# Hybrid mLSTM and gated-MLP layer followed by a top-4 mixture of experts

A Trainium2 kernel in raw Bass, and a series of changes to it. Each change is traced through the code, then its result is given.

The kernel normalises 512 tokens in four chunks of 128, forms mLSTM and gated-MLP branches by projecting with weight groups in `W[0]`, projects the result and adds the residual. A router then picks four of 32 experts per token and builds index tables, and gpsimd gathers blocks of rows from `hsrow`, while the tensor, scalar and vector engines run each block with weights that the sync engine streams into `W[0]` and `W[1]`. Block results are scattered into `yrow`, which is first cleared from `yzero`, or added into `hres`. At the end sync loads `yrow` into `yfin` and `hres` into `hfin`, and the vector engine sums, adds and normalises them. The engines are ordered against each other by explicit semaphores; some of them are counted twice, such as `s_tile[c]` (the load of `x`, then of `hfin`) and `s_grp`, reused as `f_rows`.

## The inputs

The reference program's inputs, by name, type and shape:

~~~text
x: float32 [1, 512, 1024]
norm1_gain: float32 [1, 1024]
w_in: float32 [1, 1024, 3080]
conv_qk: float32 [1, 4, 1024]
b_igate: float32 [1, 4]
b_fgate: float32 [1, 4]
mlstm_norm_gain: float32 [1, 4, 128]
gmlp_ln_gain: float32 [1, 512]
w_spatial: float32 [1, 4, 128, 128]
b_spatial: float32 [1, 4, 128]
gmlp_out_gain: float32 [1, 512]
w_out: float32 [1, 1024, 1024]
norm2_gain: float32 [1, 1024]
w_router: float32 [1, 1024, 32]
b_router: float32 [1, 32]
w_up: float32 [1, 32, 1024, 2048]
b_up: float32 [1, 32, 2048]
w_down: float32 [1, 32, 1024, 1024]
b_down: float32 [1, 32, 1024]
final_gain: float32 [1024]
~~~

## The kernel

This version passes the check below. Parts that the changes do not touch are left out, as marked.

~~~python
import concourse.bass as bass
from concourse import mybir
from contextlib import ExitStack
f32 = mybir.dt.float32
f16 = mybir.dt.float16
i32 = mybir.dt.int32
u32 = mybir.dt.uint32
ALU = mybir.AluOpType
ACT = mybir.ActivationFunctionType
AXX = mybir.AxisListType.X
P = 128
T = 512
D = 1024
NT = T // P
NK = D // P
H = 4
HD = 128
DH = H * HD
NE = 32
TOPK = 4
BT = 32
NBMAX = T * TOPK // BT + NE
NROW = (T + BT) * H
YROW = (T * TOPK + BT) * H
QC = D // H
LIMIT = 7.0
ALPHA = 1.702
EPS = 1e-6
BIG = 3.0e38
def hybrid_layer(nc, x, norm1_gain, w_in, conv_qk, b_igate, b_fgate, mlstm_norm_gain, gmlp_ln_gain,
# ... lines 31 to 33 left out
    with ctx:
        def sb(name, shape, dt=f32):
            return ctx.enter_context(nc.sbuf_tensor(name, shape, dt))
        def sem(name):
            return ctx.enter_context(nc.semaphore(name))
        def sems(name, n):
            return [sem(f"{name}{i}") for i in range(n)]
        hres = nc.dram_tensor("hres", (NROW, QC), f32, kind="Internal").ap()
        hsrow = nc.dram_tensor("hsrow", (NROW, QC), f32, kind="Internal").ap()
        yrow = nc.dram_tensor("yrow", (YROW, QC), f32, kind="Internal").ap()
        WSZ = 24576
        W = [sb("W0", [P, WSZ]), sb("W1", [P, WSZ])]
        UPH = NK * 2 * 512
        PIECE = 4096
        def up(par):
            return W[par][:, 0:2 * UPH].rearrange("p (k g h c) -> p k g h c", k=NK, g=2, h=2)
        def down(par):
            return W[par][:, 2 * UPH:3 * UPH].rearrange("p (k n) -> p k n", k=NK)
# ... lines 52 to 62 left out
        def m(n):
            off[0] += n
            return misc[:, off[0] - n:off[0]]
# ... lines 66 to 87 left out
        R = W[1]
        xnT = R[:, 0:4096].rearrange("p (k t) -> p k t", k=NK)
        HT = R[:, 0:2048].rearrange("p (b k t) -> p b k t", b=2, k=NK)
        HS = R[:, 2048:4096].rearrange("p (b n) -> p b n", b=2)
        qkpre = R[:, 4096:8216].rearrange("p (f t) -> p f t", f=8)
        WT = R[:, 4096:6144].rearrange("p (c n) -> p c n", c=NT)
# ... lines 94 to 100 left out
        G = R[:, 18456:24576]
        xin = G[:, 0:4096].rearrange("p (c n) -> p c n", c=NT)
        cm = [G[0:H, 768 * i:768 * (i + 1)].rearrange("p (c t) -> p c t", c=NT) for i in range(2)]
        Q = G[:, 1536:2048]
# ... lines 105 to 107 left out
        AT = G[:, 0:1024].rearrange("p (b n) -> p b n", b=2)
        n2row = G[:, 0:1024]
        ND = G[:, 1024:1540].rearrange("p (h d) -> p h d", h=H)
# ... lines 111 to 117 left out
        fold4 = G[:, 5424:5432]
        yzero = G[:, 5480:5608]
        sel = G[0:H, 5608:6120].rearrange("p (h t) -> p h t", h=H)
        grp = [W[0][:, 4096 * i:4096 * (i + 1)].rearrange("p (k n) -> p k n", k=NK) for i in range(6)]
        VG, VGG, QG, KG, UG, OG = range(6)
        wo = W[0][:, UPH:2 * UPH].rearrange("p (k n) -> p k n", k=NK)
        S = W[0][:, 2 * UPH:3 * UPH]
# ... lines 125 to 129 left out
        rows_src = ug[0:60, 1, 0:P]
        yfin = W[0][:, 0:16384].rearrange("p (c n) -> p c n", c=NT)
        hfin = W[0][:, 16384:20480].rearrange("p (c n) -> p c n", c=NT)
        grow, sqf, st_f = W[0][:, 20480:21504], W[0][:, 21504:22528], W[0][:, 22528:22532]
        off[0] = 8216
        def r(n):
            off[0] += n
            return R[:, off[0] - n:off[0]]
# ... lines 138 to 143 left out
        OH = r(512).rearrange("p (c k e) -> p c k e", c=NT, k=TOPK)
        OHD = r(512).rearrange("p (c k e) -> p c k e", c=NT, k=TOPK)
# ... lines 146 to 182 left out
        B = [ctx.enter_context(nc.psum_tensor(f"B{i}", [P, 512], f32)) for i in range(8)]
        s_tile = sems("s_tile", NT)
        s_late_e, s_before, s_place, s_atp, s_order = (sem("s_late_e"), sem("s_before"), sem("s_place"), sem("s_atp"),
                                                       sem("s_order"))
# ... lines 187 to 190 left out
        s_wo, s_xres = sem("s_wo"), sem("s_xres")
        s_const, s_gpart, s_gparte = sem("s_const"), sem("s_gpart"), sem("s_gparte")
        s_xsq, s_xs, s_xT, s_xTe = sem("s_xsq"), sem("s_xs"), sem("s_xT"), sem("s_xTe")
        s_rT, s_rTe = sem("s_rT"), sem("s_rTe")
# ... lines 195 to 197 left out
        s_proj, s_pev = sem("s_proj"), sem("s_pev")
        s_conv, s_sig, s_qk = sem("s_conv"), sem("s_sig"), sem("s_qk")
        s_vnm, s_vsq, s_vh = sem("s_vnm"), sem("s_vsq"), sem("s_vh")
        s_wspT, s_wspe, s_wspm = sem("s_wspT"), sem("s_wspe"), sem("s_wspm")
        s_sp, s_hg, s_hsq, s_hgr = sem("s_sp"), sem("s_hg"), sem("s_hsq"), sem("s_hgr")
        s_nm, s_s, s_k = sem("s_nm"), sem("s_s"), sem("s_k")
        s_at, s_e, s_wt, s_kw = sem("s_at"), sem("s_e"), sem("s_wt"), sem("s_kw")
        s_p, s_nd = sem("s_p"), sem("s_nd")
        s_xc, s_lsq, s_hm = sem("s_xc"), sem("s_lsq"), sem("s_hm")
        s_hT, s_hTe, s_out, s_h, s_h2, s_hs = (sem("s_hT"), sem("s_hTe"), sem("s_out"), sem("s_h"), sem("s_h2"),
                                              sem("s_hs"))
        s_nT, s_nTe, s_lg, s_lge = sem("s_nT"), sem("s_nTe"), sem("s_lg"), sem("s_lge")
        s_rowst = sems("s_rowst", NT)
        s_trash = sem("s_trash")
        s_rc, s_v8, s_ex = sem("s_rc"), sem("s_v8"), sem("s_ex")
        s_mk, s_cnt, s_nbb, s_bb, s_ug, s_tabs, s_tab = (sem("s_mk"), sem("s_cnt"), sem("s_nbb"), sem("s_bb"),
                                                                sem("s_ug"), sem("s_tabs"), sem("s_tab"))
        s_w = [sems(f"s_w{par}_", 6) for par in range(2)]
        s_yclear = sem("s_yclear")
        f_rows = s_grp[0:NT]
        s_n2row, s_ytab = sem("s_n2row"), sem("s_ytab")
        s_bu, s_bd = sems("s_bu", 2), sems("s_bd", 2)
        s_bz, s_buc, s_bdc = sem("s_bz"), sem("s_buc"), sem("s_bdc")
        m_xg, m_xT = sem("m_xg"), sem("m_xT")
        m_u = sems("m_u", 4)
        m_z, m_gl, m_sg, m_lc, m_t, m_act, m_aT = (sem(n) for n in ("m_z", "m_gl", "m_sg", "m_lc", "m_t", "m_act",
                                                                   "m_aT"))
        m_yh = sem("m_yh")
        m_y, m_yb, m_ys, m_sc, m_is, m_ig = sem("m_y"), sem("m_yb"), sem("m_ys"), sem("m_sc"), sem("m_is"), sem("m_ig")
        f_sq, f_out, f_sum = sem("f_sq"), sem("f_out"), sem("f_sum")
        f_ready, f_y, f_r = sem("f_ready"), sem("f_y"), sem("f_r")
        s_xr, s_vr, s_hsr, s_lr, s_hr = sem("s_xr"), sem("s_vr"), sem("s_hsr"), sem("s_lr"), sem("s_hr")
        ch = {n: sem(f"chain_{n}") for n in ("dve", "pool", "act")}
        def chained(eng, name):
            n = [0]
            def link(ins):
                n[0] += 1
                ins.then_inc(ch[name], 1)
                eng.wait_ge(ch[name], n[0])
            return link
        def wcols(c0):
            return w_in[0, :, c0:c0 + 512].rearrange("(k p) n -> p k n", p=P)
        AHEAD = 2
        def load_piece(eng, par, n, e):
            to = W[par][:, PIECE * n:PIECE * (n + 1)]
            if n < 4:
                src = w_up[0, e].rearrange("e (m p r) n -> (e p) m (r n)", m=4, p=P)[:, n]
            else:
                src = w_down[0, e].rearrange("e (m p r) n -> (e p) m (r n)", m=2, p=P)[:, n - 4]
            eng.dma_start(to, src).then_inc(s_w[par][n], 16)
        def load_bias_up(eng, par, e):
            src = b_up[0, e].rearrange("e (a j c) -> (e j) a c", j=H, c=128)
            eng.dma_start(bias_up[par][0:P:BT, :].rearrange("p (a c) -> p a c", c=128), src).then_inc(s_bu[par], 16)
        def load_bias_dn(eng, par, e):
            src = b_down[0, e].rearrange("e (j c) -> (e j) c", j=H)
            eng.dma_start(bias_dn[par][0:P:BT, :], src).then_inc(s_bd[par], 16)
        block = ctx.enter_context(nc.Block())
        @block.sync
        def _(sp):
            def load_x(c):
                sp.dma_start(xin[:, c, :], x[0, P * c:P * (c + 1), :]).then_inc(s_tile[c], 16)
            def load_group(slot, c0):
                sp.dma_start(grp[slot], wcols(c0)).then_inc(s_grp[slot], 16)
            load_x(0)
            load_x(1)
            load_group(VG, 1024)
            load_x(2)
            load_x(3)
            load_group(QG, 0)
            sp.wait_ge(s_const, 6)
            sp.dma_start(wg[:, :, 0:8], w_in[0, :, 2048:2056].rearrange("(k p) n -> p k n", p=P)).then_inc(s_wg, 16)
            for slot, c0 in ((KG, 512), (OG, 1536), (VGG, 2568), (UG, 2056)):
                load_group(slot, c0)
            sp.wait_ge(s_proj, 12)
            sp.dma_start(wo, w_out[0].rearrange("(k p) n -> p k n", p=P)).then_inc(s_wo, 16)
            sp.dma_start(yrow[0:T * TOPK * H, :].rearrange("(p r) (a n) -> p (r a) n", p=P, n=128),
                         yzero.unsqueeze(1).broadcast_to([P, T * TOPK * H * 2 // P, 128])).then_inc(s_yclear, 16)
            sp.wait_ge(s_wt, NT)
            sp.dma_start(n2row, norm2_gain.broadcast_to([P, D])).then_inc(s_n2row, 16)
            sp.wait_ge(s_proj, 24)
            for c in range(NT):
                sp.dma_start(xres[:, c, :], x[0, P * c:P * (c + 1), :]).then_inc(s_xres, 16)
            def first(par, n):
                load_piece(sp, par, n, slice(par, par + 1))
            first(0, 0)
            first(0, 1)
            sp.wait_ge(s_p, NT * H)
            sp.wait_ge(s_hm, NT)
            sp.wait_ge(s_hg, NT)
            first(1, 1)
            for c in range(NT):
                if c == NT - 2:
                    sp.wait_ge(s_hTe, 2 * NT)
                    first(0, 5)
                if c == NT - 1:
# ... lines 293 to 295 left out
                    for par in range(2):
                        load_bias_up(sp, par, slice(par, par + 1))
                        load_bias_dn(sp, par, slice(par, par + 1))
                sp.wait_ge(s_hs, c + 1)
                rows = slice(P * H * c, P * H * (c + 1))
                sp.dma_start(hres[rows, :].rearrange("(p j) n -> p (j n)", j=H), xres[:, c, :]).then_inc(s_rowst[c], 16)
                sp.dma_start(hsrow[rows, :].rearrange("(p j) n -> p (j n)", j=H), HS[:, c % 2, :])\
                    .then_inc(s_rowst[c], 16)
            first(0, 3)
# ... lines 305 to 314 left out
            first(1, 3)
            with sp.Fori(1, NE // 2) as i:
                for par in range(2):
                    e = bass.ts(sp.value_load(order_tab[0:1, bass.ts(2 * i + par, 1)], min_val=0, max_val=NE - 1), 1)
                    done = sp.value_load(base_tab[0:1, bass.ts(2 * i + (par - 1), 1)], min_val=1, max_val=NBMAX - 1)
                    for n in range(6):
                        sp.wait_ge((*m_u, m_yh, m_y)[n], done)
                        sp.nop(nofuse=True)
                        if n == 1:
                            sp.wait_ge(m_z, done)
                            sp.nop(nofuse=True)
                            load_bias_up(sp, par, e)
                        if n == 4:
                            sp.wait_ge(m_ys, done)
                            sp.nop(nofuse=True)
                            load_bias_dn(sp, par, e)
                        if n >= AHEAD:
                            sp.wait_ge(s_w[par][n - AHEAD], 16 * i + 16)
                        load_piece(sp, par, n, e)
            done = sp.value_load(base_tab[0:1, NE - 1:NE], min_val=NE - 1, max_val=NBMAX - 2)
            plain = sp.value_load(base_tab[0:1, NE - 2:NE - 1], min_val=NE - 2, max_val=NBMAX - 3)
            sp.wait_ge(m_u[3], done)
            sp.nop(nofuse=True)
            sp.wait_ge(m_sc, 16 * plain)
            sp.nop(nofuse=True)
            for c in range(NT):
                rows = slice(P * H * TOPK * c, P * H * TOPK * (c + 1))
                sp.dma_start(yfin[:, c, :], yrow[rows, :].rearrange("(p r) n -> p (r n)", r=H * TOPK))\
                    .then_inc(f_rows[c], 16)
            sp.wait_ge(m_y, done)
            sp.nop(nofuse=True)
            sp.dma_start(grow, final_gain.rearrange("(a n) -> a n", a=1).broadcast_to([P, D])).then_inc(s_late, 16)
            sp.wait_ge(f_ready, 1)
            for c in range(NT):
                rows = slice(P * H * c, P * H * (c + 1))
                sp.dma_start(hfin[:, c, :], hres[rows, :].rearrange("(p j) n -> p (j n)", j=H)).then_inc(s_tile[c], 16)
            for c in range(NT):
                sp.wait_ge(f_y, c + 1)
                sp.dma_start(out[0, P * c:P * (c + 1), :], hfin[:, c, :]).then_inc(f_out, 16)
            sp.wait_ge(f_out, 16 * NT)
        @block.gpsimd
        def _(pool):
            link = chained(pool, "pool")
            link(pool.memset(half[:], -0.5))
            link(pool.memset(ident[:], 0.0))
            pool.affine_select(out=ident[:], in_=ident[:], compare_op=ALU.not_equal, fill=1.0, base=0,
                               pattern=[[-1, P]], channel_multiplier=1).then_inc(s_const, 1)
            pool.memset(wg, 0.0).then_inc(s_const, 1)
            pool.memset(yzero, 0.0).then_inc(s_const, 1)
            link(pool.memset(tri, 1.0))
            pool.affine_select(out=tri, in_=tri, compare_op=ALU.is_ge, fill=0.0, base=0,
                               pattern=[[1, P]], channel_multiplier=-1).then_inc(s_const, 1)
            link(pool.memset(maskneg, 0.0))
            pool.affine_select(out=maskneg, in_=maskneg, compare_op=ALU.is_ge, fill=-BIG, base=0,
                               pattern=[[1, P]], channel_multiplier=-1).then_inc(s_const, 1)
            link(pool.memset(sel, 0.0))
            pool.affine_select(out=sel, in_=sel, compare_op=ALU.not_equal, fill=1.0, base=0,
                               pattern=[[-1, H], [0, P]], channel_multiplier=1).then_inc(s_const, 1)
            def rstd(col, n, done):
                link(pool.tensor_scalar(col, col, 1.0 / n, EPS, ALU.mult, ALU.add))
                pool.tensor_tensor(col, col, half[:, 0:col.shape[1]], ALU.pow).then_inc(done, 1)
            for c in range(NT):
                pool.wait_ge(s_xsq, c + 1)
                rstd(st[:, c:c + 1], D, s_xr)
            pool.wait_ge(s_wspe, 1)
            pool.affine_select(out=wspT.rearrange("p (g t) -> p g t", g=H), in_=wspT.rearrange("p (g t) -> p g t", g=H),
                               compare_op=ALU.is_ge, fill=0.0, base=0,
                               pattern=[[0, H], [1, P]], channel_multiplier=-1).then_inc(s_wspm, 1)
            def heads(c):
                pool.wait_ge(s_lsq, H * (c + 1))
                rstd(st[:, 24:28], HD, s_lr)
            def gate_in(c):
                pool.wait_ge(s_vsq, c + 1)
                rstd(st[:, 16 + c:17 + c], DH, s_vr)
            def gate_out(c):
                pool.wait_ge(s_hsq, c + 1)
                rstd(st[:, 20 + c:21 + c], DH, s_hsr)
# ... lines 392 to 398 left out
            pool.iota(iota_i, pattern=[[1, NBMAX]], base=0, channel_multiplier=0).then_inc(s_rc, 1)
            pool.iota(tokm_i, pattern=[[TOPK * P, NT], [1, TOPK]], base=-TOPK * T, channel_multiplier=TOPK)\
                .then_inc(s_rc, 1)
            pool.iota(part_i[:, 0:1], pattern=[[0, 1]], base=0, channel_multiplier=1).then_inc(s_rc, 1)
# ... lines 403 to 421 left out
            pool.wait_ge(s_tab, 1)
            total = pool.value_load(base_tab[0:1, NE:NE + 1], min_val=NE, max_val=NBMAX - 1)
            add_from = pool.value_load(base_tab[0:1, NE - 2:NE - 1], min_val=NE - 2, max_val=NBMAX - 3)
            def gather(g):
                pool.tensor_copy(idx_g[:], idx_tab[:, bass.ts(g, 1)]).then_inc(m_ig, 1)
                pool.wait_ge(m_ig, g + 1)
                pool.nop(nofuse=True)
                pool.indirect_dma_start(out=xg, out_offset=None, in_=hsrow,
                                        in_offset=bass.IndirectOffsetOnAxis(ap=idx_g[:, 0:1], axis=0))\
                    .then_inc(m_xg, 16)
            def scatter(g):
                pool.tensor_copy(idx_s[:], idx_y[:, bass.ts(g, 1)]).then_inc(m_is, 1)
                pool.wait_ge(m_is, g + 1)
                pool.wait_ge(m_ys, g + 1)
                pool.nop(nofuse=True)
                pool.indirect_dma_start(out=yrow, out_offset=bass.IndirectOffsetOnAxis(ap=idx_s[:, 0:1], axis=0),
                                        in_=ysb, in_offset=None).then_inc(m_sc, 16)
            def scatter_add(g):
                pool.tensor_copy(idx_s[:], idx_tab[:, bass.ts(g, 1)]).then_inc(m_is, 1)
                pool.wait_ge(m_is, g + 1)
                pool.wait_ge(m_ys, g + 1)
                pool.nop(nofuse=True)
                pool.indirect_dma_start(out=hres, out_offset=bass.IndirectOffsetOnAxis(ap=idx_s[:, 0:1], axis=0),
                                        in_=ysb, in_offset=None, compute_op=ALU.add).then_inc(m_sc, 16)
            gather(0)
            pool.wait_ge(m_xT, 1)
            gather(1)
            pool.wait_ge(m_xT, 2)
            gather(2)
            pool.wait_ge(m_xT, 3)
            gather(3)
            pool.wait_ge(s_ytab, 1)
            pool.wait_ge(s_yclear, 16)
            scatter(0)
            with pool.Fori(4, add_from + 3) as g:
                pool.wait_ge(m_xT, g)
                pool.nop(nofuse=True)
                gather(g)
                pool.wait_ge(m_sc, 16 * (g - 3))
                pool.nop(nofuse=True)
                scatter(g - 3)
            with pool.If_lt(pool.to_reg(add_from + 2), pool.to_reg(total)):
                with pool.Fori(add_from + 3, total + 1) as g:
                    pool.wait_ge(m_xT, g)
                    pool.nop(nofuse=True)
                    gather(g)
                    pool.wait_ge(m_sc, 16 * (g - 3))
                    pool.nop(nofuse=True)
                    scatter_add(g - 3)
            for back in (2, 1):
                g = pool.value_load(base_tab[0:1, NE + back:NE + back + 1], min_val=NE - back, max_val=NBMAX - 1 - back)
                pool.wait_ge(m_sc, 16 * g)
                pool.nop(nofuse=True)
                scatter_add(g)
            pool.wait_ge(m_sc, 16 * total)
            pool.nop(nofuse=True)
            pool.wait_ge(m_xg, 16 * total + 16)
            pool.nop(nofuse=True)
            pool.memset(idx_s[:], 0).then_inc(f_ready, 1)
            for c in range(NT):
                pool.wait_ge(f_sq, c + 1)
                rstd(st_f[:, c:c + 1], D, f_r)
        @block.scalar
        def _(act):
            link = chained(act, "act")
            rows = rows_src
            for r0, n, src in ((0, 8, norm1_gain[0].rearrange("(k p) -> k p", p=P)), (8, 4, mlstm_norm_gain[0]),
                               (12, 4, gmlp_out_gain[0].rearrange("(k p) -> k p", p=P)),
                               (16, 8, norm2_gain[0].rearrange("(k p) -> k p", p=P)),
                               (24, 32, conv_qk[0].rearrange("j (f p) -> (j f) p", p=P)), (56, 4, b_spatial[0])):
                act.dma_start(rows[r0:r0 + n, :], src).then_inc(s_rows, 16)
            for c in range(NT):
                act.wait_ge(s_tile[c], 16)
                act.activation(qkT[:, 2 * c:2 * c + 2, :], xin[:, c, :].rearrange("p (a n) -> p a n", a=2), ACT.Square,
                               accum_out=st[:, c:c + 1]).then_inc(s_xsq, 1)
# ... lines 497 to 523 left out
            def sigmoid_o(c):
                act.wait_ge(s_proj, 13 + c)
                act.activation(osig[:, c, :], B[c % 2][:], ACT.Sigmoid).then_inc(s_pev, 1)
            def gelu_vg(c):
                act.wait_ge(s_proj, 17 + 2 * c)
                act.activation(vg[:, c, :], B[0][:], ACT.Gelu_apprx_tanh, accum_out=st[:, 8 + c:9 + c])\
                    .then_inc(s_pev, 1)
            def gelu_u(c):
                act.wait_ge(s_proj, 18 + 2 * c)
                act.activation(ug[:, c, :], B[1][:], ACT.Gelu_apprx_tanh).then_inc(s_pev, 1)
            def after_squares():
                if squares[0]:
                    act.wait_ge(*squares[0])
            squares = [None]
            def squares_vg(c):
                act.wait_ge(s_vnm, c + 1)
                after_squares()
                act.activation(vsqj, vg[:, c, :], ACT.Square, bias=st[:, 12 + c:13 + c],
                               accum_out=st[:, 16 + c:17 + c]).then_inc(s_vsq, 1)
                squares[0] = (s_vsq, c + 1)
            def squares_gating(c):
                act.wait_ge(s_hg, c + 1)
                after_squares()
                act.activation(vsqj, hcat[:, c, DH:D], ACT.Square, accum_out=st[:, 20 + c:21 + c]).then_inc(s_hsq, 1)
                squares[0] = (s_hsq, c + 1)
# ... lines 549 to 556 left out
            def squares_heads(c):
                act.wait_ge(s_xc, c + 1)
                after_squares()
                for h in range(H):
                    act.activation(vsqj[:, HD * h:HD * (h + 1)], hcat[:, c, HD * h:HD * (h + 1)], ACT.Square,
                                   accum_out=st[:, 24 + h:25 + h]).then_inc(s_lsq, 1)
                squares[0] = (s_lsq, H * (c + 1))
            def squares_h(c):
                act.wait_ge(s_h, 2 * (c + 1))
                if c >= 1:
                    act.wait_ge(s_h2, c)
                act.activation(sq1k, xres[:, c, :], ACT.Square, accum_out=st[:, 40 + c:41 + c]).then_inc(s_h2, 1)
# ... lines 569 to 586 left out
            act.wait_ge(s_tab, 1)
            total = act.value_load(base_tab[0:1, NE:NE + 1], min_val=NE, max_val=NBMAX - 1)
            with act.Fori(0, total) as g:
                act.wait_ge(m_gl, g + 1)
                act.activation(sg, z[:, 0:256], ACT.Sigmoid, scale=ALPHA).then_inc(m_sg, 1)
# ... lines 592 to 597 left out
        def _(dve):
            link = chained(dve, "dve")
            V = nc.vector
            V.memset(qkpre[:, :, 0:3], 0.0)
            link(V.memset(vaug[:, :, :, HD:HD + 1], 1.0))
            def x_norm(c):
                dve.wait_ge(s_xr, c + 1)
                V.tensor_scalar(xin[:, c, :], xin[:, c, :], st[:, c:c + 1], None, ALU.mult).then_inc(s_xs, 1)
# ... lines 606 to 643 left out
            def silu(f):
                dve.wait_ge(s_sig, f + 1)
                V.scalar_tensor_tensor(qkT[:, f, :], qkT[:, f, :], 1.0 if f < 4 else HD ** -0.5,
                                       sigtmp[:, f % 2, :], ALU.mult, ALU.mult).then_inc(s_qk, 1)
# ... lines 648 to 689 left out
            def vg_mean(c):
                dve.wait_ge(s_pev, 17 + 2 * c)
                V.tensor_scalar(st[:, 12 + c:13 + c], st[:, 8 + c:9 + c], -1.0 / DH, None, ALU.mult).then_inc(s_vnm, 1)
            def vg_norm(c):
                dve.wait_ge(s_vr, c + 1)
                link(V.tensor_scalar(vg[:, c, :], vg[:, c, :], st[:, 12 + c:13 + c], st[:, 16 + c:17 + c],
                                     ALU.add, ALU.mult))
                V.tensor_tensor(vg[:, c, :], vg[:, c, :], lng, ALU.mult).then_inc(s_vh, 1)
            def gating(c):
                dve.wait_ge(s_sp, c + 1)
                dve.wait_ge(s_pev, 18 + 2 * c)
                for g in range(H):
                    ins = V.scalar_tensor_tensor(hcat[:, c, DH + P * g:DH + P * (g + 1)], B[7][:, P * g:P * (g + 1)],
                                                 rowsT[:, 56 + g:57 + g], ug[:, c, P * g:P * (g + 1)], ALU.add, ALU.mult)
                ins.then_inc(s_hg, 1)
            def gating_norm(c):
                dve.wait_ge(s_hsr, c + 1)
                V.tensor_scalar(hcat[:, c, DH:D], hcat[:, c, DH:D], st[:, 20 + c:21 + c], None, ALU.mult)\
                    .then_inc(s_hgr, 1)
# ... lines 709 to 716 left out
            def weights(c):
                dve.wait_ge(s_e, c + 1)
                dve.wait_ge(s_s, c + 1)
                V.tensor_tensor(WT[:, c, :], AT[:, c % 2, :], B[3][:], ALU.mult).then_inc(s_wt, 1)
# ... lines 721 to 747 left out
            def heads_gate(c):
                dve.wait_ge(s_lr, c + 1)
                for h in range(H):
                    s = slice(HD * h, HD * (h + 1))
                    ins = V.scalar_tensor_tensor(hcat[:, c, s], hcat[:, c, s], st[:, 24 + h:25 + h], osig[:, c, s],
                                                 ALU.mult, ALU.mult)
                ins.then_inc(s_hm, 1)
            def cat_evac(c):
                for hf in range(2):
                    dve.wait_ge(s_hT, 2 * c + hf + 1)
                    V.tensor_tensor(HT[:, c % 2, 4 * hf:4 * hf + 4, :], B[2 + hf][:].rearrange("p (k t) -> p k t", k=4),
                                    rowsT[:, 8 + 4 * hf:12 + 4 * hf].unsqueeze(2).broadcast_to([P, 4, P]), ALU.mult)\
                        .then_inc(s_hTe, 1)
            def residual(c, n):
                dve.wait_ge(s_out, 2 * c + n + 1)
                if c == 0 and n == 0:
                    dve.wait_ge(s_xres, 16 * NT)
                s = slice(512 * n, 512 * (n + 1))
                V.tensor_tensor(xres[:, c, s], B[n][:], xres[:, c, s], ALU.add).then_inc(s_h, 1)
            def by_row(row, m, r):
                return row.rearrange("p (m j i r) -> p m r j i", m=4, j=H, r=2)[:, m, r]
            def by_group(row, m, r):
                return row.rearrange("p (j m r i) -> p m r j i", j=H, m=4, r=2)[:, m, r]
# ... lines 771 to 781 left out
            def norm_evac(c):
                for hf in range(2):
                    dve.wait_ge(s_nT, 2 * c + hf + 1)
                    V.tensor_tensor(hnT[:, c % 2, 4 * hf:4 * hf + 4, :], B[4 + hf][:].rearrange("p (k t) -> p k t", k=4),
                                    n2g[:, 4 * hf:4 * hf + 4].unsqueeze(2).broadcast_to([P, 4, P]), ALU.mult)\
                        .then_inc(s_nTe, 1)
            def top_experts(c):
# ... lines 789 to 794 left out
                link(V.max_index(i8[:, c, :], v8[:, c, :], logits[:, c, :]))
                link(V.tensor_copy(idxf[:, c, :], i8[:, c, 0:TOPK]))
                link(V.tensor_tensor(OH[:, c], iota_f[:, 0:NE].unsqueeze(1).broadcast_to([P, TOPK, NE]),
                                     idxf[:, c, :].unsqueeze(2).broadcast_to([P, TOPK, NE]), ALU.is_equal))
                link(V.tensor_reduce(Mk[:, c, :], OH[:, c].rearrange("p k e -> p e k"), AXX, ALU.add))
                V.tensor_copy(Mk16[:, c, :], Mk[:, c, :]).then_inc(s_mk, 1)
            def heads(c):
                numerators(c)
                heads_norm(c)
# ... lines 804 to 813 left out
            for c in range(NT):
# ... lines 815 to 824 left out
                if c == 0:
# ... lines 826 to 833 left out
                    link(V.tensor_copy(partf[:, 1:3], part_i[:, 1:3]))
                    link(V.tensor_scalar(partf[:, 3:4], partf[:, 1:2], float(T * TOPK * H), None, ALU.add))
                    V.tensor_scalar(partf[:, 2:3], partf[:, 2:3], float(H), None, ALU.mult)
                    link(V.tensor_copy(partf[:, 0:1], part_i[:, 0:1]))
                    V.tensor_scalar(late[:, 1:2], partf[:, 0:1], 1.5, None, ALU.is_gt)
                    link(V.tensor_scalar(expb, ones, partf[:, 0:1], None, ALU.mult))
            top_experts(NT - 1)
            V.tensor_tensor(gate, v8[:, :, 0:TOPK], v8[:, :, 0:1].broadcast_to([P, NT, TOPK]), ALU.subtract)\
                .then_inc(s_v8, 1)
            dve.wait_ge(s_cnt, 1)
# ... lines 844 to 855 left out
            link(V.scalar_tensor_tensor(pos, bbs[:, 0:NE].unsqueeze(1).broadcast_to([P, NT, NE]), float(BT),
                                        B[2][:, 0:128].rearrange("p (c e) -> p c e", c=NT), ALU.mult, ALU.add))
            link(V.tensor_tensor(OHD, OH, pos.unsqueeze(2).broadcast_to([P, NT, TOPK, NE]), ALU.mult))
            link(V.tensor_reduce(dest, OHD, AXX, ALU.add))
            desti = lo.bitcast(i32)
# ... lines 861 to 869 left out
            link(V.tensor_tensor(U16, slots, lo_b, ALU.is_equal))
            V.tensor_tensor(UT16, U16, tokm.unsqueeze(2).broadcast_to([P, NT * TOPK, BT]), ALU.mult)
            V.tensor_tensor(G16, blocks, hi_b, ALU.is_equal).then_inc(s_ug, 1)
            dve.wait_ge(s_place, 1)
# ... lines 874 to 884 left out
            V.tensor_scalar(rowf, B[4][:, 0:NBMAX], 0.0, partf[:, 2:3], ALU.is_equal, ALU.mult)
            link(V.tensor_scalar(tok_i, B[4][:, 0:NBMAX], float(T * TOPK), None, ALU.add))
            link(V.tensor_scalar(tok_i, tok_i, 2, 2, ALU.logical_shift_right, ALU.logical_shift_left))
            V.scalar_tensor_tensor(idx_tab[:], tok_i, partf[:, 1:2], rowf, ALU.add, ALU.add).then_inc(s_tab, 1)
# ... lines 889 to 892 left out
            link(V.reciprocal(grec, gsum))
            link(V.tensor_tensor(gate, gate, grec.unsqueeze(2).broadcast_to([P, NT, TOPK]), ALU.mult))
            V.tensor_tensor(Ug.rearrange("p (c k) t -> p c k t", c=NT), U16.rearrange("p (c k) t -> p c k t", c=NT),
                            gate.unsqueeze(3).broadcast_to([P, NT, TOPK, BT]), ALU.mult).then_inc(s_ug, 1)
            dve.wait_ge(s_tabs, 2)
            V.tensor_copy(gate_s, B[7][0:BT, 0:NBMAX]).then_inc(s_small_tab, 1)
# ... lines 899 to 918 left out
            def block_out(g, par):
                dve.wait_ge(m_y, g)
                dve.wait_ge(m_is, g)
                V.tensor_tensor(ysb, B[5][:, 0:QC], bias_dn[par], ALU.add).then_inc(m_yb, 1)
                dve.wait_ge(m_yb, g + 1)
                V.tensor_scalar(ysb, ysb, gate_tab[:, bass.ts(g, 1)], None, ALU.mult).then_inc(m_ys, 1)
            def act_turn(g, lead):
                if lead:
                    dve.wait_ge(m_y, g)
                dve.wait_ge(m_act, g + 1)
                V.transpose(aT, z[:, 0:256]).then_inc(m_aT, 1)
            def x_turn(g):
                dve.wait_ge(m_xg, 16 * g + 16)
                V.transpose(xT, xg).then_inc(m_xT, 1)
            V.memset(ysb, 0.0).then_inc(m_yb, 1)
            dve.wait_ge(m_yb, 1)
            dve.wait_ge(s_tab, 1)
            x_turn(0)
            def expert(par, i, first, last):
                dve.wait_ge(s_bu[par], 16 * i + 16)
                dve.nop(nofuse=True)
                V.stream_shuffle(bias_up[par], bias_up[par], [0] * BT).then_inc(s_buc, 1)
                dve.wait_ge(s_buc, 2 * i + (par + 1))
                dve.nop(nofuse=True)
                lead = not isinstance(first, int)
                block_front(first, par, lead)
                act_turn(first, lead)
                if lead:
                    block_out(first, 1 - par)
                dve.wait_ge(s_bd[par], 16 * i + 16)
                dve.nop(nofuse=True)
                V.stream_shuffle(bias_dn[par], bias_dn[par], [0] * BT).then_inc(s_bdc, 1)
                dve.wait_ge(s_bdc, 2 * i + (par + 1))
                dve.nop(nofuse=True)
                with dve.If_lt(dve.to_reg(first + 1), dve.to_reg(last)):
                    with dve.Fori(first + 1, last) as g:
                        block_front(g, par, True)
                        act_turn(g, True)
                        block_out(g, par)
            def base(e):
                return dve.value_load(base_tab[0:1, bass.ts(e, 1)], min_val=1, max_val=NBMAX - 1)
            expert(0, 0, 0, base(1))
            expert(1, 0, base(1), base(2))
            with dve.Fori(1, NE // 2) as i:
                for par in range(2):
                    expert(par, i, base(2 * i + par), base(2 * i + par + 1))
            block_out(dve.value_load(base_tab[0:1, NE:NE + 1], min_val=NE, max_val=NBMAX - 1), 1)
            def sums(c):
                dve.wait_ge(f_rows[c], 32)
                link(V.tensor_tensor(yfin[:, c, 0:2 * D], yfin[:, c, 0:2 * D], yfin[:, c, 2 * D:4 * D], ALU.add))
                link(V.tensor_tensor(yfin[:, c, 0:D], yfin[:, c, 0:D], yfin[:, c, D:2 * D], ALU.add))
            def add_residual(c):
                dve.wait_ge(s_tile[c], 32)
                V.tensor_tensor(hfin[:, c, :], hfin[:, c, :], yfin[:, c, 0:D], ALU.add).then_inc(f_sum, 1)
            def final_norm(c):
                dve.wait_ge(f_r, c + 1)
                V.scalar_tensor_tensor(hfin[:, c, :], hfin[:, c, :], st_f[:, c:c + 1], grow, ALU.mult, ALU.mult)\
                    .then_inc(f_y, 1)
            for c in range(NT):
                sums(c)
            add_residual(0)
            dve.wait_ge(s_late, 48)
            for c in range(NT):
                if c + 1 < NT:
                    add_residual(c + 1)
                final_norm(c)
        @block.tensor
        def _(pe):
            mm = nc.tensor.matmul
            def project(n, lhs, rhs, slot):
                pe.wait_ge(s_grp[slot], 16)
                if n >= 2:
                    pe.wait_ge(s_pev, n - 1)
                for k in range(NK):
                    ins = mm(B[n % 2][:], lhs(k), rhs(k), start=(k == 0), stop=(k == NK - 1))
                ins.then_inc(s_proj, 1)
            def tokens(n, c, slot):
                project(n, lambda k: xnT[:, k, P * c:P * (c + 1)], lambda k: grp[slot][:, k, :], slot)
            pe.wait_ge(s_const, 1)
            pe.wait_ge(s_rows, 96)
            nc.tensor.transpose(B[5][:, 0:60], rows_src, ident[0:60, 0:60]).then_inc(s_rT, 1)
# ... lines 1000 to 1012 left out
                tokens(c, c, VG)
                if c + 2 < NT:
                    turn_x(c + 2)
            pe.wait_ge(s_wg, 16)
            for k in range(NK):
                a = k % 4
                ins = mm(B[4][BT * a:BT * (a + 1), :], wg[:, k, :], xnT[:, k, :], start=(k < 4), stop=(k >= 4))
            ins.then_inc(s_gpart, 1)
            for f in range(8):
                slot, col = (QG, KG)[f // 4], 128 * (f % 4)
                project(4 + f, lambda k: grp[slot][:, k, col:col + 128], lambda k: xnT[:, k, :], slot)
                if f == 0:
                    pe.wait_ge(s_gparte, 1)
                    for c in range(NT):
                        ins = mm(B[5][:, 8 * c:8 * (c + 1)], gpart[:, P * c:P * (c + 1)], fold4, start=True, stop=True)
                    ins.then_inc(s_gates, 1)
                if f == 1:
                    pe.wait_ge(s_lf, 1)
                    pe.wait_ge(s_const, 6)
                    mm(B[5][:, 0:16], tri, lf, start=True, stop=True).then_inc(s_btok, 1)
                if f == 2:
                    pe.wait_ge(s_rtok, 1)
                    for c in range(NT):
                        mm(B[5][0:H, P * c:P * (c + 1)], rtok[:, H * c:H * (c + 1)], ident[:], start=True, stop=True)
                        ins = mm(B[4][0:H, P * c:P * (c + 1)], lf[:, H * c:H * (c + 1)], tri, start=True, stop=True)
                    ins.then_inc(s_rbT, 1)
                if f == 6:
                    pe.wait_ge(s_q, 1)
                    picks = ident[:].rearrange("p (q n) -> p q n", q=4)[:, :, 0:H]
                    for c in range(NT):
                        ins = mm(B[5][:, 16 * c:16 * (c + 1)], Q[:, P * c:P * (c + 1)], picks, start=True, stop=True)
                    ins.then_inc(s_tq, 1)
                    pe.wait_ge(s_late, 32)
                    for g in range(H):
                        ins = nc.tensor.transpose(B[4][:, P * g:P * (g + 1)], wsp_src[:, g, :], ident[:])
                    ins.then_inc(s_wspT, 1)
            def spatial(c):
                pe.wait_ge(s_vh, c + 1)
                pe.wait_ge(*((s_hg, c) if c >= 1 else (s_wspm, 1)))
                for g in range(H):
                    ins = mm(B[7][:, P * g:P * (g + 1)], wspT[:, P * g:P * (g + 1)], vg[:, c, P * g:P * (g + 1)],
                             start=True, stop=True)
                ins.then_inc(s_sp, 1)
            def chunk_products(c):
                t = slice(P * c, P * (c + 1))
                if c >= 1:
                    pe.wait_ge(s_at, c)
# ... lines 1060 to 1163 left out
            def table(U, G, bank):
                for a in range(NT * TOPK):
                    ins = mm(B[bank][0:BT, 0:NBMAX], U[:, a, :], G[:, a, :], start=(a == 0), stop=(a == NT * TOPK - 1))
                ins.then_inc(s_tabs, 1)
            def spread_table(n, sp, small, bank):
                pe.wait_ge(s_small_tab, n)
                mm(B[bank][:, 0:NBMAX], sp.rearrange("p j t -> p (j t)"), small, start=True, stop=True)\
                    .then_inc(s_spread, 1)
# ... lines 1172 to 1181 left out
            def block_up(g, par, before, loaded):
                pe.wait_ge(m_xT, g + 1)
                if before:
                    pe.wait_ge(m_z, g)
                for k in range(NK):
                    if loaded is not None and k % 2 == 0:
                        pe.wait_ge(s_w[par][k // 2], loaded)
                        pe.nop(nofuse=True)
                    for j in range(H):
                        ins = mm(B[0][BT * j:BT * (j + 1), :].rearrange("p (g h c) -> p g h c", g=2, h=2),
# ... lines 1192 to 1195 left out
            def block_down(g, par, loaded):
                pe.wait_ge(m_aT, g)
                pe.wait_ge(m_yb, g)
                for q in range(NK):
                    if loaded is not None and q % 4 == 0:
                        pe.wait_ge(s_w[par][4 + q // 4], loaded)
                        pe.nop(nofuse=True)
                    for j in range(H):
                        ins = mm(B[5][BT * j:BT * (j + 1), 0:QC], aT[:, BT * q:BT * (q + 1)],
# ... lines 1205 to 1207 left out
            def expert(par, i, first, last):
                lead = not isinstance(first, int)
                block_up(first, par, lead, 16 * i + 16)
                if lead:
                    block_down(first, 1 - par, 16 * i + 16 * par)
                with pe.If_lt(pe.to_reg(first + 1), pe.to_reg(last)):
                    with pe.Fori(first + 1, last) as g:
                        block_up(g, par, True, None)
                        block_down(g, par, 16 * i + 16)
            def base(e):
                return pe.value_load(base_tab[0:1, bass.ts(e, 1)], min_val=1, max_val=NBMAX - 1)
            pe.wait_ge(s_tab, 1)
            expert(0, 0, 0, base(1))
            expert(1, 0, base(1), base(2))
            with pe.Fori(1, NE // 2) as i:
                for par in range(2):
                    expert(par, i, base(2 * i + par), base(2 * i + par + 1))
            total = pe.value_load(base_tab[0:1, NE:NE + 1], min_val=NE, max_val=NBMAX - 1)
            block_down(total, 1, 16 * (NE // 2))
_INS = ["x", "norm1_gain", "w_in", "conv_qk", "b_igate", "b_fgate", "mlstm_norm_gain", "gmlp_ln_gain",
        "w_spatial", "b_spatial", "gmlp_out_gain", "w_out", "norm2_gain", "w_router", "b_router",
        "w_up", "b_up", "w_down", "b_down", "final_gain"]
_OUTS = [((1, T, D), "float32")]
def kernel(**inputs):
# ... lines 1232 to 1237 left out
    for name in _INS:
        a = _np.ascontiguousarray(inputs[name])
        arrays[f"in_{name}_dram"] = a
        args.append(nc.dram_tensor(f"in_{name}_dram", a.shape, _mybir.dt.from_np(a.dtype), kind="ExternalInput").ap())
    for i, (shape, dtype) in enumerate(_OUTS):
        dt = _mybir.dt.from_np(_np.dtype(dtype))
        args.append(nc.dram_tensor(f"out_{i}_dram", shape, dt, kind="ExternalOutput").ap())
# ... lines 1245 to 1248 left out
~~~

## The check

Each version is built for the chip and then run in the instruction-level simulator with its race detector on. The run must end, and the outputs must be finite and agree with the reference within bounds. A version can fail by a data race (a PSUM bank conflict among them), a semaphore race, a deadlock, NaN or inf, wrong values, a read of memory that it has not written, or a refusal by the build. The simulator fills memory that was never written with NaN and refuses most reads of bytes that still belong to an earlier tile.

## Change 1, to the kernel above

~~~diff
--- before.py
+++ after.py
@@ -213,7 +213,7 @@
         s_mk, s_cnt, s_nbb, s_bb, s_ug, s_tabs, s_tab = (sem("s_mk"), sem("s_cnt"), sem("s_nbb"), sem("s_bb"),
                                                                 sem("s_ug"), sem("s_tabs"), sem("s_tab"))
         s_w = [sems(f"s_w{par}_", 6) for par in range(2)]
-        s_yclear = sem("s_yclear")
+        s_yzero, s_yclear = sem("s_yzero"), sem("s_yclear")
         f_rows = s_grp[0:NT]
         s_n2row, s_ytab = sem("s_n2row"), sem("s_ytab")
         s_bu, s_bd = sems("s_bu", 2), sems("s_bd", 2)
@@ -264,12 +264,13 @@
             load_x(2)
             load_x(3)
             load_group(QG, 0)
-            sp.wait_ge(s_const, 6)
+            sp.wait_ge(s_const, 5)
             sp.dma_start(wg[:, :, 0:8], w_in[0, :, 2048:2056].rearrange("(k p) n -> p k n", p=P)).then_inc(s_wg, 16)
             for slot, c0 in ((KG, 512), (OG, 1536), (VGG, 2568), (UG, 2056)):
                 load_group(slot, c0)
             sp.wait_ge(s_proj, 12)
             sp.dma_start(wo, w_out[0].rearrange("(k p) n -> p k n", p=P)).then_inc(s_wo, 16)
+            sp.wait_ge(s_yzero, 1)
             sp.dma_start(yrow[0:T * TOPK * H, :].rearrange("(p r) (a n) -> p (r a) n", p=P, n=128),
                          yzero.unsqueeze(1).broadcast_to([P, T * TOPK * H * 2 // P, 128])).then_inc(s_yclear, 16)
             sp.wait_ge(s_wt, NT)
@@ -360,7 +361,7 @@
             pool.affine_select(out=ident[:], in_=ident[:], compare_op=ALU.not_equal, fill=1.0, base=0,
                                pattern=[[-1, P]], channel_multiplier=1).then_inc(s_const, 1)
             pool.memset(wg, 0.0).then_inc(s_const, 1)
-            pool.memset(yzero, 0.0).then_inc(s_const, 1)
+            pool.memset(yzero, 0.0).then_inc(s_yzero, 1)
             link(pool.memset(tri, 1.0))
             pool.affine_select(out=tri, in_=tri, compare_op=ALU.is_ge, fill=0.0, base=0,
                                pattern=[[1, P]], channel_multiplier=-1).then_inc(s_const, 1)
@@ -964,7 +965,7 @@
                     expert(par, i, base(2 * i + par), base(2 * i + par + 1))
             block_out(dve.value_load(base_tab[0:1, NE:NE + 1], min_val=NE, max_val=NBMAX - 1), 1)
             def sums(c):
-                dve.wait_ge(f_rows[c], 32)
+                dve.wait_ge(s_tile[c], 32)
                 link(V.tensor_tensor(yfin[:, c, 0:2 * D], yfin[:, c, 0:2 * D], yfin[:, c, 2 * D:4 * D], ALU.add))
                 link(V.tensor_tensor(yfin[:, c, 0:D], yfin[:, c, 0:D], yfin[:, c, D:2 * D], ALU.add))
             def add_residual(c):
@@ -1028,7 +1029,7 @@
                     ins.then_inc(s_gates, 1)
                 if f == 1:
                     pe.wait_ge(s_lf, 1)
-                    pe.wait_ge(s_const, 6)
+                    pe.wait_ge(s_const, 5)
                     mm(B[5][:, 0:16], tri, lf, start=True, stop=True).then_inc(s_btok, 1)
                 if f == 2:
                     pe.wait_ge(s_rtok, 1)
~~~

The change gives the memset of yzero its own semaphore s_yzero, lowers two waits on s_const from 6 to 5, and makes sums wait on s_tile[c] instead of f_rows[c]. Two things are to be checked: whether s_const at 5 covers every write that its waiters depend on, and whether s_tile[c] at 32 guarantees that the copy into yfin[:, c, :] has landed before sums reads it.

Gpsimd now increments `s_const` at the `affine_select` calls into `ident`, `tri`, `maskneg` and `sel` and at `pool.memset(wg, 0.0)`: five in all. A wait for 5 therefore needs every one. Sync's load into `wg[:, :, 0:8]` lands on zeroed memory, and the tensor engine reads a finished `tri`. The one write taken out of the count, `yzero`, is read by sync's copy into `yrow`, which now stands behind `sp.wait_ge(s_yzero, 1)`.

`s_tile[c]` gets 16 from `load_x(c)` and 16 from the `hfin` load, so 32 needs the whole `hfin` load. Sync issues all four `yfin` copies before it. Both copies have 128 as the outermost dimension on both sides, so by the Trainium skill's "DMA: Bandwidth & Descriptors" each runs on all 16 engines. That page also says a semaphore increment is a strongly ordered write, landing only after every earlier write from its engine. Sixteen `hfin` increments thus follow all sixteen shares of `yfin[:, c, :]`, and `sums` reads landed data.

Verdict: it passes the check.

Result: the version passed the check.

## Change 2, on top of change 1

~~~diff
--- before.py
+++ after.py
@@ -965,11 +965,11 @@
                     expert(par, i, base(2 * i + par), base(2 * i + par + 1))
             block_out(dve.value_load(base_tab[0:1, NE:NE + 1], min_val=NE, max_val=NBMAX - 1), 1)
             def sums(c):
-                dve.wait_ge(s_tile[c], 32)
+                dve.wait_ge(f_rows[c], 32)
                 link(V.tensor_tensor(yfin[:, c, 0:2 * D], yfin[:, c, 0:2 * D], yfin[:, c, 2 * D:4 * D], ALU.add))
                 link(V.tensor_tensor(yfin[:, c, 0:D], yfin[:, c, 0:D], yfin[:, c, D:2 * D], ALU.add))
             def add_residual(c):
-                dve.wait_ge(s_tile[c], 32)
+                dve.wait_ge(s_tile[c], 48)
                 V.tensor_tensor(hfin[:, c, :], hfin[:, c, :], yfin[:, c, 0:D], ALU.add).then_inc(f_sum, 1)
             def final_norm(c):
                 dve.wait_ge(f_r, c + 1)
~~~

The change makes sums wait on f_rows[c] at 32 instead of s_tile[c], and raises the wait on s_tile[c] in add_residual from 32 to 48. Two things are to be checked: whether f_rows[c] at 32 means that yfin[:, c, :] is loaded, and whether the increments of s_tile[c] issued before add_residual's wait add up to 48.

`f_rows = s_grp[0:NT]` names the semaphores of slots 0 to 3. Each gets 16 once from `load_group`, for `VG`, `VGG`, `QG` and `KG`, and 16 from sync's copy of `yrow` into `yfin[:, c, :]`. The sum is 32, so `dve.wait_ge(f_rows[c], 32)` passes exactly when that copy has landed, and all four `sums` calls complete.

`s_tile[c]` is incremented by 16 in `load_x(c)` and by 16 at the load of `hfin[:, c, :]`. That makes 32, against a wait for 48 in `add_residual`.

The vector engine calls `add_residual(0)` straight after the four `sums` and stops there with `s_tile[0]` at 32. Sync has issued its `hfin` loads and holds `sp.wait_ge(f_y, 1)`; after it, sync increments only `f_out`. `f_y` is incremented in `final_norm`, which the vector engine reaches only after `add_residual(0)`. The vector engine waits for 16 more that no remaining sync line sends, and sync waits for the vector engine, so the kernel deadlocks.

Verdict: it deadlocks.

Result: the version deadlocked.

~~~text
DeadlockException: Deadlock detected!
simulate(): machine quiescent with 16 timeline(s) still parked — deadlock:
  The program has branches, so an instruction said to be still to come may never run.
  Core 0: DVE is stuck at I-2038 (TensorTe
~~~

## Change 3, on top of change 1

~~~diff
--- before.py
+++ after.py
@@ -965,7 +965,7 @@
                     expert(par, i, base(2 * i + par), base(2 * i + par + 1))
             block_out(dve.value_load(base_tab[0:1, NE:NE + 1], min_val=NE, max_val=NBMAX - 1), 1)
             def sums(c):
-                dve.wait_ge(s_tile[c], 32)
+                dve.wait_ge(f_rows[c], 32)
                 link(V.tensor_tensor(yfin[:, c, 0:2 * D], yfin[:, c, 0:2 * D], yfin[:, c, 2 * D:4 * D], ALU.add))
                 link(V.tensor_tensor(yfin[:, c, 0:D], yfin[:, c, 0:D], yfin[:, c, D:2 * D], ALU.add))
             def add_residual(c):
~~~

The change makes sums wait on f_rows[c] at 32 instead of s_tile[c] at 32 before it adds within yfin. Two things are to be checked: whether f_rows[c] reaches 32 only once the copy from yrow into yfin[:, c, :] has landed, and whether the wait on s_tile[c] in add_residual by itself orders the load of hfin[:, c, :] before its use.

`f_rows[c]` is `s_grp[c]`. Two transfers increment it: `load_group` once for slot `c`, adding 16, and sync's copy from `yrow` into `yfin[:, c, :]`, adding 16. Their sum is exactly 32, and the Trainium skill's "DMA: Bandwidth & Descriptors" says that only the full 16 of a transfer means all its data landed. The wait for 32 therefore needs the complete `yfin` copy. Within `sums`, `link` makes the vector engine wait for each addition before the next one reads its result.

`s_tile[c]` gets 16 from `load_x(c)` and 16 from the load of `hfin[:, c, :]`, again 32 in all, so `dve.wait_ge(s_tile[c], 32)` in `add_residual` needs the whole `hfin` load by itself. That load's source is also final: sync issues it after `sp.wait_ge(f_ready, 1)`, and gpsimd sets `f_ready` only after `pool.wait_ge(m_sc, 16 * total)`, with every scatter into `hres` done. The `yfin` operand comes from `sums(c)`, earlier on the same engine and already awaited through `link`.

Verdict: it passes the check.

Result: the version passed the check.
